# Reordering the streaming of layer 0's remaining modulation weight chunks: load groups, buffer slots, issue waits and the placement of their products in the attention and projection phases

A Trainium2 kernel in raw Bass, reviewed for correctness before it was run.

## The reference

~~~python
import math
import jax, jax.numpy as jnp
from jax import lax
import numpy as np
D_MODEL = 1024
BATCH = 1
SEQ = 256
DEPTH = 4
GRID_W = 64
CTX_LEN = 256
N_MIXERS = 3
N_A = (DEPTH + 2) // 3
N_B = (DEPTH + 1) // 3
N_C = DEPTH // 3
DA_HEADS = 8
DA_HEAD_DIM = D_MODEL // (2 * DA_HEADS)
Q_BLOCK = 128
RET_HEADS = 4
RET_QK_DIM = D_MODEL // RET_HEADS
RET_V_DIM = 2 * RET_QK_DIM
RET_CHUNK = 128
NA_HEADS = 16
NA_HEAD_DIM = D_MODEL // NA_HEADS
NA_KH = 8
NA_KW = 16
FFN_HIDDEN = -(-8 * D_MODEL // (3 * 256)) * 256
ROPE_BASE = 10000.0
EPS = 1e-6
F32 = jnp.float32
kernel_name = 'hybrid_diffattn_retention_natten_prefix_trunk'
def _rms(x):
    x32 = x.astype(F32)
    return x32 * lax.rsqrt(jnp.mean(x32 * x32, axis=-1, keepdims=True) + EPS)
def rms_norm(x, g):
    return (_rms(x) * g.astype(F32)).astype(x.dtype)
def modulate(x, g, shift, scale):
    return rms_norm(x, g) * (1 + scale) + shift
def ada_mod(cond, w, b):
    m = jax.nn.silu(cond) @ w + b
    return [a[:, None, :] for a in jnp.split(m, 6, axis=-1)]
def axial_rope(x, rows, cols):
    d = x.shape[-1]
    f = d // 4
    inv = ROPE_BASE ** (-jnp.arange(f, dtype=F32) / f)
    ang = jnp.concatenate([rows.astype(F32)[:, None] * inv, cols.astype(F32)[:, None] * inv], axis=-1)[:, None, :]
    cos, sin = jnp.cos(ang), jnp.sin(ang)
    x32 = x.astype(F32)
    x1, x2 = x32[..., : d // 2], x32[..., d // 2:]
    return jnp.concatenate([x1 * cos - x2 * sin, x1 * sin + x2 * cos], axis=-1).astype(x.dtype)
def swiglu(h, w_in, w_out):
    a, b = jnp.split(h @ w_in, 2, axis=-1)
    return (jax.nn.silu(a) * b) @ w_out
def _diff_core(q, k, v, lam, scale):
    s = jnp.einsum('bqnd,bknd->bnqk', q, k).astype(F32) * scale
    p = jax.nn.softmax(s, axis=-1)
    b, n, tq, tk = p.shape
    p = p.reshape(b, n // 2, 2, tq, tk)
    a = p[:, :, 0] - lam * p[:, :, 1]
    return jnp.einsum('bhqk,bkhe->bqhe', a.astype(v.dtype), v)
def diff_attention(hx, hz, w_qkv, w_o, lam_p, subln_g, lam_init, rows, cols, need_ctx):
    B, L, D = hx.shape
    H, dh = DA_HEADS, DA_HEAD_DIM
    def qkv(h):
        T = h.shape[1]
        q, k, v = jnp.split(h @ w_qkv, 3, axis=-1)
        return q.reshape(B, T, 2 * H, dh), k.reshape(B, T, 2 * H, dh), v.reshape(B, T, H, 2 * dh)
    qx, kx, vx = qkv(hx)
    qz, kz, vz = qkv(hz)
    qx = axial_rope(qx, rows, cols)
    kx = axial_rope(kx, rows, cols)
    lp = lam_p.astype(F32)
    lam = jnp.exp(jnp.sum(lp[0] * lp[1])) - jnp.exp(jnp.sum(lp[2] * lp[3])) + lam_init
    scale = dh ** -0.5
    k_all = jnp.concatenate([kx, kz], axis=1)
    v_all = jnp.concatenate([vx, vz], axis=1)
    nb = L // Q_BLOCK
    qb = jnp.moveaxis(qx.reshape(B, nb, Q_BLOCK, 2 * H, dh), 1, 0)
    ox = lax.map(lambda qi: _diff_core(qi, k_all, v_all, lam, scale), qb)
    ox = jnp.moveaxis(ox, 0, 1).reshape(B, L, H, 2 * dh)
    def finish(o):
        o = rms_norm(o, subln_g) * (1.0 - lam_init)
        return o.reshape(B, o.shape[1], H * 2 * dh) @ w_o
    out_x = finish(ox)
    out_z = finish(_diff_core(qz, kz, vz, lam, scale)) if need_ctx else None
    return out_x, out_z
def _retention_scan(q, k, v, log_g, S0, inclusive):
    B, T, H, dk = q.shape
    dv = v.shape[-1]
    C = RET_CHUNK
    n = T // C
    def chunks(a):
        return jnp.moveaxis(a.astype(F32).reshape(B, n, C, H, a.shape[-1]), 1, 0)
    idx = jnp.arange(C, dtype=F32)
    diff = idx[:, None] - idx[None, :]
    mask = (diff >= 0) if inclusive else (diff > 0)
    dmat = jnp.where(mask[None], jnp.exp(jnp.maximum(diff, 0.0)[None] * log_g[:, None, None]), 0.0)
    xi = jnp.exp((idx[:, None] + 1.0) * log_g[None, :])
    zeta = jnp.exp((C - 1.0 - idx)[:, None] * log_g[None, :])
    decay_c = jnp.exp(C * log_g)
    def step(S, inp):
        qc, kc, vc = inp
        s = jnp.einsum('bihd,bjhd->bhij', qc, kc) * dmat
        o = jnp.einsum('bhij,bjhe->bihe', s, vc) + jnp.einsum('bihd,bhde->bihe', qc, S) * xi[None, :, :, None]
        S = S * decay_c[None, :, None, None] + jnp.einsum('bjhd,bjhe->bhde', kc * zeta[None, :, :, None], vc)
        return S, o
    S, o = lax.scan(step, S0, (chunks(q), chunks(k), chunks(v)))
    return jnp.moveaxis(o, 0, 1).reshape(B, T, H, dv), S
def retention(hx, hz, w_in, w_o, decay_logit, rows, cols, need_ctx):
    B = hx.shape[0]
    H, dk, dv = RET_HEADS, RET_QK_DIM, RET_V_DIM
    def proj(h):
        T = h.shape[1]
        q, k, v, g = jnp.split(h @ w_in, [H * dk, 2 * H * dk, 2 * H * dk + H * dv], axis=-1)
        return q.reshape(B, T, H, dk), k.reshape(B, T, H, dk) * dk ** -0.5, v.reshape(B, T, H, dv), g
    qx, kx, vx, gx = proj(hx)
    qz, kz, vz, gz = proj(hz)
    qx = axial_rope(qx, rows, cols)
    kx = axial_rope(kx, rows, cols)
    log_g = jax.nn.log_sigmoid(decay_logit.astype(F32))
    S0 = jnp.zeros((B, H, dk, dv), F32)
    def flip(a):
        return a[:, ::-1]
    oz_f, Sz_f = _retention_scan(qz, kz, vz, log_g[0], S0, True)
    ox_f, _ = _retention_scan(qx, kx, vx, log_g[0], Sz_f, True)
    oz_b, Sz_b = _retention_scan(flip(qz), flip(kz), flip(vz), log_g[1], S0, False)
    ox_b, _ = _retention_scan(flip(qx), flip(kx), flip(vx), log_g[1], Sz_b, False)
    def finish(o, g):
        T = o.shape[1]
        o = _rms(o).reshape(B, T, H * dv).astype(g.dtype)
        return (jax.nn.silu(g) * o) @ w_o
    out_x = finish(ox_f + flip(ox_b), gx)
    out_z = finish(oz_f + flip(oz_b), gz) if need_ctx else None
    return out_x, out_z
def neighborhood_attention(hx, hz, w_qkv, w_o, rpb, need_ctx):
    B, L, D = hx.shape
    H, dh = NA_HEADS, NA_HEAD_DIM
    R = L // GRID_W
    W = GRID_W
    kh = min(NA_KH, R)
    kw = NA_KW
    scale = dh ** -0.5
    def qkv(h):
        T = h.shape[1]
        q, k, v = jnp.split(h @ w_qkv, 3, axis=-1)
        return q.reshape(B, T, H, dh), k.reshape(B, T, H, dh), v.reshape(B, T, H, dh)
    qx, kx, vx = qkv(hx)
    qz, kz, vz = qkv(hz)
    kg = kx.reshape(B, R, W, H, dh)
    vg = vx.reshape(B, R, W, H, dh)
    col = jnp.arange(W)
    cs = jnp.clip(col - kw // 2, 0, W - kw)
    col_ok = (col[None, :] >= cs[:, None]) & (col[None, :] < cs[:, None] + kw)
    dc_idx = jnp.clip(col[None, :] - col[:, None] + NA_KW - 1, 0, 2 * NA_KW - 2)
    rpb32 = rpb.astype(F32)
    def row_block(args):
        r, qr = args
        rs = jnp.clip(r - kh // 2, 0, R - kh)
        kb = lax.dynamic_slice_in_dim(kg, rs, kh, axis=1)
        vb = lax.dynamic_slice_in_dim(vg, rs, kh, axis=1)
        dr_idx = rs + jnp.arange(kh) - r + NA_KH - 1
        bias = rpb32[:, dr_idx[:, None, None], dc_idx[None, :, :]]
        bias = jnp.where(col_ok[None, None], bias, -jnp.inf).transpose(0, 2, 1, 3)
        s_lat = jnp.einsum('bqhd,bkwhd->bhqkw', qr, kb).astype(F32) * scale + bias
        s_ctx = jnp.einsum('bqhd,bnhd->bhqn', qr, kz).astype(F32) * scale
        s = jnp.concatenate([s_lat.reshape(B, H, W, kh * W), s_ctx], axis=-1)
        p = jax.nn.softmax(s, axis=-1).astype(vb.dtype)
        p_lat = p[..., : kh * W].reshape(B, H, W, kh, W)
        return (jnp.einsum('bhqkw,bkwhd->bqhd', p_lat, vb)
                + jnp.einsum('bhqn,bnhd->bqhd', p[..., kh * W:], vz))
    qg = jnp.moveaxis(qx.reshape(B, R, W, H, dh), 1, 0)
    ox = lax.map(row_block, (jnp.arange(R), qg))
    out_x = jnp.moveaxis(ox, 0, 1).reshape(B, L, D) @ w_o
    out_z = None
    if need_ctx:
        s = jnp.einsum('bqhd,bkhd->bhqk', qz, kz).astype(F32) * scale
        p = jax.nn.softmax(s, axis=-1).astype(vz.dtype)
        oz = jnp.einsum('bhqk,bkhd->bqhd', p, vz)
        out_z = oz.reshape(B, oz.shape[1], D) @ w_o
    return out_x, out_z
def setup_inputs(seed: int = 0) -> dict:
    key = jax.random.key(seed)
    ks = jax.random.split(key, 24)
    D = D_MODEL
    def nrm(k, shape, s):
        return jax.random.normal(k, shape, F32) * s
    gamma0 = 1.0 - 2.0 ** (-5.0 - jnp.arange(RET_HEADS, dtype=F32))
    decay_base = jnp.log(gamma0) - jnp.log1p(-gamma0)
    ret_in_w = 2 * RET_HEADS * RET_QK_DIM + 2 * RET_HEADS * RET_V_DIM
    return {
        'x': nrm(ks[0], (BATCH, SEQ, D), 1.0),
        'c': nrm(ks[1], (BATCH, D), 1.0),
        'ctx': nrm(ks[2], (BATCH, CTX_LEN, D), 1.0),
        'c_ctx': nrm(ks[3], (D,), 1.0),
        'w_ada': nrm(ks[4], (DEPTH, D, 6 * D), 0.5 * D ** -0.5),
        'b_ada': nrm(ks[5], (DEPTH, 6 * D), 0.02),
        'norm_g': 1.0 + nrm(ks[6], (DEPTH, 2, D), 0.02),
        'ffn_in': nrm(ks[7], (DEPTH, D, 2 * FFN_HIDDEN), D ** -0.5),
        'ffn_out': nrm(ks[8], (DEPTH, FFN_HIDDEN, D), FFN_HIDDEN ** -0.5),
        'final_g': 1.0 + nrm(ks[9], (D,), 0.02),
        'da_w_qkv': nrm(ks[10], (N_A, D, 3 * D), D ** -0.5),
        'da_w_o': nrm(ks[11], (N_A, D, D), D ** -0.5),
        'da_lambda': nrm(ks[12], (N_A, 4, DA_HEAD_DIM), 0.1),
        'da_subln': 1.0 + nrm(ks[13], (N_A, 2 * DA_HEAD_DIM), 0.02),
        'ret_w_in': nrm(ks[14], (N_B, D, ret_in_w), D ** -0.5),
        'ret_w_o': nrm(ks[15], (N_B, RET_HEADS * RET_V_DIM, D), (RET_HEADS * RET_V_DIM) ** -0.5),
        'ret_decay': decay_base[None, None, :] + nrm(ks[16], (N_B, 2, RET_HEADS), 0.1),
        'na_w_qkv': nrm(ks[17], (N_C, D, 3 * D), D ** -0.5),
        'na_w_o': nrm(ks[18], (N_C, D, D), D ** -0.5),
        'na_rpb': nrm(ks[19], (N_C, NA_HEADS, 2 * NA_KH - 1, 2 * NA_KW - 1), 0.02),
    }
def reference(x, c, ctx, c_ctx, w_ada, b_ada, norm_g, ffn_in, ffn_out, final_g,
              da_w_qkv, da_w_o, da_lambda, da_subln,
              ret_w_in, ret_w_o, ret_decay,
              na_w_qkv, na_w_o, na_rpb):
    B, L, D = x.shape
    t = jnp.arange(L)
    rows = t // GRID_W
    cols = t % GRID_W
    z = ctx
    cz = c_ctx[None, :]
    ia = ib = ic = 0
    for li in range(DEPTH):
        kind = li % N_MIXERS
        need_ctx = li < DEPTH - 1
        sh1, sc1, gt1, sh2, sc2, gt2 = ada_mod(c, w_ada[li], b_ada[li])
        zsh1, zsc1, zgt1, zsh2, zsc2, zgt2 = ada_mod(cz, w_ada[li], b_ada[li])
        hx = modulate(x, norm_g[li, 0], sh1, sc1)
        hz = modulate(z, norm_g[li, 0], zsh1, zsc1)
        if kind == 0:
            lam_init = 0.8 - 0.6 * math.exp(-0.3 * li)
            ox, oz = diff_attention(hx, hz, da_w_qkv[ia], da_w_o[ia], da_lambda[ia], da_subln[ia],
                                    lam_init, rows, cols, need_ctx)
            ia += 1
        elif kind == 1:
            ox, oz = retention(hx, hz, ret_w_in[ib], ret_w_o[ib], ret_decay[ib], rows, cols, need_ctx)
            ib += 1
        else:
            ox, oz = neighborhood_attention(hx, hz, na_w_qkv[ic], na_w_o[ic], na_rpb[ic], need_ctx)
            ic += 1
        x = x + gt1 * ox
        x = x + gt2 * swiglu(modulate(x, norm_g[li, 1], sh2, sc2), ffn_in[li], ffn_out[li])
        if need_ctx:
            z = z + zgt1 * oz
            z = z + zgt2 * swiglu(modulate(z, norm_g[li, 1], zsh2, zsc2), ffn_in[li], ffn_out[li])
    return rms_norm(x, final_g)
_drawn_inputs = setup_inputs
def setup_inputs(seed=0):
    import zlib
    import numpy as np
    out = dict(_drawn_inputs(seed))
    spreads = {}
    factors = {'norm_g': 3.697, 'final_g': 7.923, 'da_lambda': 4.369, 'da_subln': 7.722, 'na_rpb': 64.0}
    for name, (base, spread) in spreads.items():
        noise = np.random.default_rng([zlib.crc32(name.encode()), seed]).standard_normal(out[name].shape)
        drawn = base * np.exp(spread * noise) if base else spread * noise
        out[name] = __import__('jax').numpy.asarray(drawn.astype(out[name].dtype))
    for name, factor in factors.items():
        out[name] = (out[name] * factor).astype(out[name].dtype)
    return out
~~~

## The kernel before

This version passed the check below.

Parts that the change does not touch are left out, as marked.

~~~python
import math
from contextlib import ExitStack
import numpy as np
import concourse.bass as bass
from concourse import mybir
F32 = mybir.dt.float32
F32R = mybir.dt.float32r
F16 = mybir.dt.float16
ALU = mybir.AluOpType
ACT = mybir.ActivationFunctionType
AX = mybir.AxisListType
P = 128
D = 1024
KT = D // P
SEQ = 256
CTX = 256
TOK = SEQ + CTX
DEPTH = 4
GRID_W = 64
ROWS = SEQ // GRID_W
HIDDEN = -(-8 * D // (3 * 256)) * 256
JT = HIDDEN // P
DA_HEADS = 8
DA_DIM = D // (2 * DA_HEADS)
RET_HEADS = 4
RET_QK = D // RET_HEADS
RET_V = 2 * RET_QK
ET = RET_V // P
NA_HEADS = 16
NA_KH, NA_KW = 8, 16
NA_DIM = D // NA_HEADS
RPB_W = 2 * NA_KW - 1
RPB_PAD = 2 * GRID_W - 1
MOD = 6 * KT
EPS = 1e-6
WARM = 3
RING = 4
AHEAD = RING
ADA_RING = 2
ADA_FIRST = 2 * KT
ADA_PAIRS = (0, 1, 2, 3, 4, 4, 4, 4)
ADA_GROUPS = ((16, 0, (16, 17, 0, 1, 5, 2)), (22, 1, (6, 3)), (24, 0, (7, 20)), (26, 1, (21, 3)), (28, 0, (7, 20)),
              (30, 1, (21, 3)), (32, 0, (22, 20)), (34, 1, (21,)), (35, 0, (22, 23)), (37, 1, (20, 21)), (39, 0, (22,)))
ADA_MIXER = 40
ADA_VALUES = 3
ADA_TILE = ((0, 1, 1), (0, 0, 2), (1, 1, 2), (1, 1, 2), (1, 1, 2), (1, 2, 2), (1, 2, 2), (1, 2, 2))
ADA_TAIL = (1, 10)
ADA_PROJECT = (1, 1, 1, 0, 0, 0)
LOOPED = 4
ADA_TRIPS = ((10, 4), (1, 0))
RET_HIGHS, RET_LOWS = 13, 11
RET_SPLIT = (8, 9, 12, 10, 11, 13, 14, 15)
OUT_REST = (3, 0, 1, 2, 4, 5)
WIDE = SEQ + 2
OUT_AHEAD = 4
OUT_PARTS = ((0, 4), (4, 2), (6, 2))
HALVES = (slice(0, D // 2), slice(D // 2, D))
V_BANKS = ((0, 1, 2, 3), (6, 7, 4, 5))
LAST_O, LAST_MS = 4, 5
Q_AHEAD = 3
Q_BETWEEN = 2
COLS = (slice(0, SEQ), slice(SEQ, TOK))
MS_BANKS = ((3, 4), (7, 6))
KINDS = [li % 3 for li in range(DEPTH)]
MIXER_UNITS = {0: 4 * KT, 1: RET_HEADS * 12 + 2 * KT, 2: 4 * KT}
FFN_UNITS = 3 * JT
UNITS = sum(MIXER_UNITS[k] + FFN_UNITS for k in KINDS)
def shape_tables():
    t = np.arange(SEQ)
    rows, cols = (t // GRID_W).astype(np.float32), (t % GRID_W).astype(np.float32)
    def angles(f):
        inv = (np.float32(10000.0) ** (-np.arange(f, dtype=np.float32) / np.float32(f))).astype(np.float32)
        return np.concatenate([inv[:, None] * rows, inv[:, None] * cols], 0).astype(np.float32)
    a = angles(DA_DIM // 4)
    half = DA_DIM // 2
    ang = np.stack([a[p % half] for p in range(P)])
    sign = np.array([1.0 if p % DA_DIM < half else -1.0 for p in range(P)], np.float32)[:, None]
    c, s = np.cos(ang), np.sin(ang) * sign
    q = np.float32(DA_DIM ** -0.5)
    da_rope = np.stack([c * q, s * q, c, s], 1).astype(np.float32)
    b = angles(RET_QK // 4)
    ret_rope = np.stack([np.cos(b), np.sin(b)], 1).astype(np.float32)
    key = (np.arange(2)[None, :, None] * P + np.arange(P)[:, None, None])
    qry = np.arange(SEQ)[None, None, :]
    ret_exp = np.stack([np.maximum(qry - key, 0), np.maximum(key - qry, 0),
                        CTX + qry - key, CTX - qry + key], 1).astype(np.float16)
    col = np.arange(GRID_W)
    cs = np.clip(col - NA_KW // 2, 0, GRID_W - NA_KW)
    ok = (col[None, :] >= cs[:, None]) & (col[None, :] < cs[:, None] + NA_KW)
    mask = np.where(ok, 0.0, -3.0e38).astype(np.float32)
    return {"da_rope": da_rope, "ret_rope": ret_rope, "ret_exp": ret_exp,
            "na_mask": np.concatenate([mask, mask], 0), "ident": np.eye(P, dtype=np.float32)}
class Links:
    def __init__(self, eng, sem):
        self.eng, self.sem, self.base, self.n = eng, sem, 0, 0
    def __call__(self, ins):
        self.n += 1
        ins.then_inc(self.sem, 1)
        self.eng.wait_ge(self.sem, self.base + self.n)
    def loop(self, trips, per):
        return _LinkedLoop(self, trips, per)
class _LinkedLoop:
    def __init__(self, links, trips, per):
        self.links, self.trips, self.per = links, trips, per
        self.start = links.n
        self.loop = links.eng.Fori(0, trips)
    def __enter__(self):
        i = self.loop.__enter__()
        self.links.base, self.links.n = i * self.per + self.start, 0
        return i
    def __exit__(self, *error):
        if error[0] is None:
            assert self.links.n == self.per, self.links.n
        self.links.base, self.links.n = 0, self.start + self.trips * self.per
        return self.loop.__exit__(*error)
class Layer:
    def __init__(self, sem, li, first_unit):
        self.li, self.kind, self.par = li, KINDS[li], li % 2
        self.n, self.nf = first_unit, first_unit + MIXER_UNITS[self.kind]
        self.zq = li < DEPTH - 1
        self.W = TOK if self.zq else SEQ
        self.na = self.kind == 2
        self.da = sum(k == 0 for k in KINDS[:li])
        self.banks = 6 if self.zq else 4
        self.groups = (3 if self.zq else 2) * (2 if self.na else 1)
        self.first = (5 if self.kind != 1 else 6) if self.zq else KT
        if self.zq:
            self.half_done = sem(f"half_done_{li}")
        self.v_done = sem(f"v_done_{li}")
        self.s_done = sem(f"s_done_{li}")
        if self.kind != 2:
            self.osq_ready = sem(f"osq_ready_{li}")
            self.oms_done = sem(f"oms_done_{li}")
            self.ors_ready = sem(f"ors_ready_{li}")
        self.y_ready = sem(f"y_ready_{li}")
        self.y_hi_ready = sem(f"y_hi_ready_{li}")
        self.y_lo_ready = sem(f"y_lo_ready_{li}")
        if self.kind == 1:
            self.darg_ready = sem(f"darg_ready_{li}")
            self.dexp_ready = sem(f"dexp_ready_{li}")
            self.rot_ready = sem(f"rot_ready_{li}")
            self.high_ready = sem(f"high_ready_{li}")
            self.low_ready = sem(f"low_ready_{li}")
            self.sT_ready = sem(f"sT_ready_{li}")
            self.o_done = sem(f"o_done_{li}")
            self.silu_g = sem(f"silu_g_{li}")
            self.osum_step = sem(f"osum_step_{li}")
        else:
            self.v_act = sem(f"v_act_{li}")
            self.v_dve = sem(f"v_dve_{li}")
            self.qk_dve = sem(f"qk_dve_{li}")
            self.qk_act = sem(f"qk_act_{li}")
            self.negmax = sem(f"negmax_{li}")
            self.e_ready = sem(f"e_ready_{li}")
            self.a_ready = sem(f"a_ready_{li}")
            self.t_done = sem(f"t_done_{li}")
            self.aT_ready = sem(f"aT_ready_{li}")
            self.vst_ready = sem(f"vst_ready_{li}")
            self.pv_done = sem(f"pv_done_{li}")
        if not self.zq:
            self.shift_high = sem(f"shift_high_{li}")
            self.scaled_ready = sem(f"scaled_ready_{li}")
        self.silu_ready = sem(f"silu_ready_{li}")
        self.u_free = sem(f"u_free_{li}")
        self.u_hi_ready = sem(f"u_hi_ready_{li}")
        self.u_lo_ready = sem(f"u_lo_ready_{li}")
        self.out_done = sem(f"out_done_{li}")
def ada_start(li):
    return ADA_MIXER if li == 0 else MOD * (li + 1)
def ada_last(li):
    return MOD * (li + 2) - ada_start(li) - sum(trips * per for trips, per in ADA_TRIPS)
def first_unit_of(c):
    return c // 2 + 4 * (c % 2) if c < KT else c
def out_bank(L, m):
    return ((7, 6) if L.zq else (6, 7))[m] if m < 2 else OUT_REST[m - 2]
def turned_bank(g, sub):
    return (1, 4, 5)[g] if sub else g
def da_banks(L):
    return (3, 7) if L.zq else (LAST_O, LAST_MS)
def score_order(L):
    return (0, 1, 2, 4, 5, 3) if L.zq and not L.na else tuple(range(L.banks))
def trunk(nc, xT_in, cond_in, weights, ada_w, ada_b, gains, final_g, lam_in, subln_in, decay_in,
          rpb_in, da_rope_in, ret_rope_in, ret_exp_in, na_mask_in, ident_in, out, layers=DEPTH):
    with ExitStack() as ctx:
        def sb(name, shape, dt=F32, at=ctx):
            return at.enter_context(nc.sbuf_tensor(name, shape, dt))
        def sem(name):
            return ctx.enter_context(nc.semaphore(name))
        mod = sb("mod", [P, 2, MOD, 2])
        amp = sb("amp", [P, 2, 2, KT, 2])
        ada_sum = sb("ada_sum", [P, LOOPED, 2])
        bias_ada = sb("bias_ada", [P, DEPTH, MOD])
        gain = sb("gain", [P, DEPTH, 2, KT])
        gain_f = sb("gain_f", [P, KT])
        eps_c = sb("eps_c", [P, 1])
        one_c = sb("one_c", [P, 1])
        ones = sb("ones", [P, P])
        ident = sb("ident", [P, P])
        lam_sum = sb("lam_sum", [P, 2, 2])
        neg_lam = sb("neg_lam", [P, 2])
        subln = sb("subln", [P, 2])
        logit = sb("logit", [P, 2 * RET_HEADS])
        log_g = sb("log_g", [P, 2, RET_HEADS])
        lg_cur = sb("lg_cur", [P, 2])
        open_shift = sb("open_shift", [P, 8])
        w_raw = sb("w_raw", [P, RING, D])
        w_hi = sb("w_hi", [P, RING, D], F32R)
        w_lo = sb("w_lo", [P, RING, D], F32R)
# ... lines 209 to 261 left out
            with ExitStack() as s2:
                ry = sb("ry", [P, RET_HEADS * ET, TOK], F32, s2)
                sb("before_raw_q", [P, 4, TOK], F32, s2)
                rq = sb("rq", [P, 4, TOK], F32, s2)
                sb("before_raw_s", [P, 8, TOK], F32, s2)
                sT = sb("sT", [P, 3, TOK], F32, s2)
            with ExitStack() as s2:
                sb("before_parts", [P, RET_HEADS * ET, TOK], F32, s2)
                rq_hi = sb("rq_hi", [P, 4, TOK], F32R, s2)
                rq_lo = sb("rq_lo", [P, 4, TOK], F32R, s2)
                rv_hi = sb("rv_hi", [P, 4, RET_V], F32R, s2)
                rv_lo = sb("rv_lo", [P, 4, RET_V], F32R, s2)
            ry_lo = sb("ry_lo", [P, RET_HEADS * ET, TOK], F32R, s)
            ry_hi = sb("ry_hi", [P, RET_HEADS * ET, TOK], F32R, s)
            sT_lo = sb("sT_lo", [P, 3, TOK], F32R, s)
            sT_hi = sb("sT_hi", [P, 3, TOK], F32R, s)
            sb("before_tables", [P, 2, TOK], F32, s)
            ret_rope = sb("ret_rope", [P, 2, SEQ], F32, s)
            ret_exp = sb("ret_exp", [P, 4, 2, SEQ], F16, s)
            decay = sb("decay", [P, 2, 2, SEQ], F32, s)
            darg = sb("darg", [P, 2, SEQ], F32, s)
        rpb_skew = nc.dram_tensor("rpb_skew", (NA_HEADS * 7, GRID_W, RPB_PAD), F32, kind="Internal").ap()
        low_banks = ctx.enter_context(nc.psum_tensor("low_banks", [P, 4, TOK], F32))
        high_banks = ctx.enter_context(nc.psum_tensor("high_banks", [P, 4, TOK], F32))
        bank = [low_banks[:, b, :] for b in range(4)] + [high_banks[:, b, :] for b in range(4)]
        def raw_part(L, m):
            return bank[out_bank(L, m)][:, 0:SEQ]
        cond_p = high_banks[:, :, :].rearrange("p (c a) n -> p c (a n)", c=2)
        cond_row = ada_rest[0:1, 4:6, :]
        cond_wide = [low_banks[:, 0:2, :], high_banks[:, 1:3, :]]
        raw_loaded = [sem(f"raw_loaded{r}") for r in range(RING)]
        small_in, table_in = sem("small_in"), sem("table_in")
        x_loaded = [sem(f"x_loaded{i}") for i in range(2)]
        hi_ready, lo_ready, unit_used = sem("hi_ready"), sem("lo_ready"), sem("unit_used")
        ada_loaded = [sem(f"ada_loaded{r}") for r in range(ADA_RING)]
        pair_loaded = [sem(f"pair_loaded{g}") for g in range(5)]
        cond_loaded, cond_spread = sem("cond_loaded"), sem("cond_spread")
        ratio_ready, second_scaled = sem("ratio_ready"), sem("second_scaled")
        rest_loaded = [sem(f"rest_loaded{g}") for g in range(2)]
        ada_done, mod_ready, cond_ready, consts = sem("ada_done"), sem("mod_ready"), sem("cond_ready"), sem("consts")
        dve_own, act_own = sem("dve_own"), sem("act_own")
        small_parts, small_exps = sem("small_parts"), sem("small_exps")
        x_new, sq_ready = (sem("x_new"), sem("z_new")), (sem("x_sq_ready"), sem("z_sq_ready"))
        ssum_step = (sem("x_ssum_step"), sem("z_ssum_step"))
        ms_done, rstd_ready = (sem("x_ms_done"), sem("z_ms_done")), (sem("x_rstd_ready"), sem("z_rstd_ready"))
        norm_t, h_hi_ready = (sem("x_norm_t"), sem("z_norm_t")), (sem("x_h_hi_ready"), sem("z_h_hi_ready"))
        h_ready = (sem("x_h_ready"), sem("z_h_ready"))
        h_full_ready, h_full_used = (sem("x_h_full_ready"), sem("z_h_full_ready")), sem("h_full_used")
        fin_ready, stored = sem("fin_ready"), sem("stored")
        skew_in, skew_out = sem("skew_in"), sem("skew_out")
        bias_in = [sem("bias_in0"), sem("bias_in1")]
        plan = []
        first_unit = 0
        for li in range(layers):
            plan.append(Layer(sem, li, first_unit))
            first_unit += MIXER_UNITS[KINDS[li]] + FFN_UNITS
        UN = first_unit
        SMALL = 16 * 5
        NORMS = 2 * layers
        apart = [0]
        for L in plan:
            apart += [KT - L.first, 4 if L.zq else 0]
        def z_tiles(q):
            return sum(apart[:q])
        mod_flat = mod[:, :, :, :].rearrange("p l a c -> p (l a) c")
        bias_flat = bias_ada[:, :, :].rearrange("p l a -> p (l a)")
        lam_sb = ada_rest[:, 6, 0:8 * DA_DIM].rearrange("p (l a d) -> p l a d", l=2, a=4)
        lam_pr = ada_rest[:, 6, 8 * DA_DIM:12 * DA_DIM].rearrange("p (l a d) -> p l a d", l=2, a=2)
        h_full = ada_rest[:, 7, :].rearrange("p (r n) -> p r n", r=2)
        def ada_slot(i):
            if i < 20:
                return (ada_first[:, i, :] if i < 12 else ada_rest[:, i - 12, :]).rearrange("p (a n) -> p a n", a=4)
            return v_all[:, :, 2 * P * (i - 20):2 * P * (i - 20) + 2 * P]
        def quarters(t):
            return t.rearrange("p (a n) -> p a n", a=4)
        block = ctx.enter_context(nc.Block())
        def gate_buf(e):
            return lnm[:, :] if e % 2 == 0 else darg[:, :, :].rearrange("p a n -> p (a n)")
        @block.sync
        def _(sp):
            def loads(c, i=0, stride=0):
                if c >= UN:
                    return
                r = c % RING
                if c >= KT + RING:
                    sp.wait_ge(lo_ready, i * (2 * stride) + 2 * (c - RING + 1))
                elif c >= RING:
                    sp.wait_ge(unit_used, c - RING + 1)
                sp.dma_start(w_raw[:, r, :], weights[bass.ds(i * stride + first_unit_of(c), 1)]
                             .rearrange("a p n -> (a p) n")).then_inc(raw_loaded[r], 16)
            def load_range(c, end):
                end = min(end, UN)
                while (end - c) % RING:
                    loads(c)
                    c += 1
                if end > c:
                    with sp.Fori(0, (end - c) // RING) as i:
                        for j in range(RING):
                            loads(c + j, i, RING)
            def ada_chunk(a, slot):
                return sp.dma_start(ada_slot(slot), quarters(ada_w[a:a + 1].rearrange("a p n -> (a p) n")))
            def ada_pair(m):
                for j in range(2):
                    ada_chunk(j * KT + m, 2 * m + j).then_inc(pair_loaded[ADA_PAIRS[m]], 16)
            def ada_rest_load(g):
                a, s, slots = ADA_GROUPS[g]
                for j, slot in enumerate(slots):
                    ada_chunk(a + j, slot).then_inc(rest_loaded[s], 16)
            def ada_load(li, r, i, per):
                sp.wait_ge(ada_done, i * per + (r + ada_start(li) - 1))
                sp.dma_start(ada_raw[:, r % 2, :], ada_w[bass.ds(i * per + (r + ada_start(li)), 1)]
                             .rearrange("a p n -> (a p) n")).then_inc(ada_loaded[r % 2], 16)
            sp.dma_start(cond_row, cond_in.unsqueeze(0)).then_inc(cond_loaded, 16)
            for i in range(2):
                sp.dma_start(xT[:, 4 * i:4 * i + 4, :], xT_in[:, 4 * i:4 * i + 4, :]).then_inc(x_loaded[i], 16)
                if i == 0:
                    sp.dma_start(bias_ada[:, :, :], ada_b).then_inc(pair_loaded[0], 16)
                    sp.dma_start(gain[:, :, :, :], gains).then_inc(pair_loaded[0], 16)
            ada_pair(0)
            loads(0)
            loads(1)
            ada_pair(1)
            ada_pair(2)
            sp.dma_start(lam_sb[:, :, :, :], lam_in.partition_broadcast(P)).then_inc(small_in, 16)
            sp.dma_start(logit[:, :], decay_in.partition_broadcast(P)).then_inc(small_in, 16)
            for dst, src in ((subln, subln_in), (ident, ident_in), (gain_f, final_g)):
                sp.dma_start(dst[:, :], src).then_inc(small_in, 16)
            loads(2)
            loads(3)
            for m in range(3, KT):
                ada_pair(m)
            loads(4)
            loads(5)
            sp.wait_ge(ada_done, 6)
            ada_rest_load(0)
            loads(6)
            loads(7)
            sp.wait_ge(ada_done, 8)
            ada_rest_load(1)
            for c in range(KT, KT + RING):
                loads(c)
            at = KT + RING
            load_range(at, 22)
            sp.wait_ge(plan[0].vst_ready, 2)
            sp.wait_ge(ada_done, 22)
            ada_rest_load(2)
            load_range(22, 24)
            sp.wait_ge(plan[0].vst_ready, 4)
            sp.wait_ge(ada_done, 24)
            ada_rest_load(3)
            sp.wait_ge(ada_done, 26)
            ada_rest_load(4)
            load_range(24, 26)
            sp.wait_ge(ada_done, 28)
            ada_rest_load(5)
            load_range(26, 28)
            sp.wait_ge(plan[0].vst_ready, 6)
            sp.wait_ge(ada_done, 30)
            ada_rest_load(6)
            load_range(28, 30)
            sp.wait_ge(ada_done, 32)
            ada_rest_load(7)
            load_range(30, plan[0].nf)
            at = plan[0].nf
            sp.wait_ge(plan[0].vst_ready, KT)
            sp.wait_ge(ada_done, 34)
            ada_rest_load(8)
            sp.wait_ge(ada_done, 35)
            ada_rest_load(9)
            sp.wait_ge(ada_done, 37)
            ada_rest_load(10)
            def bias_load(L, t, slot, reused):
                row = GRID_W * RPB_PAD
                if reused:
                    sp.wait_ge(L.negmax, t * L.banks - L.banks)
                for sub in range(2):
                    for qr in range(ROWS):
                        src = bass.AP(tensor=rpb_skew.tensor, offset=(ROWS - 1 - qr) * row + GRID_W - 1,
                                      ap=[[7 * row, NA_HEADS], [RPB_PAD - 1, GRID_W], [row, ROWS], [1, GRID_W]])
                        lo = GRID_W * (qr % 2)
                        dst = bias[lo:lo + GRID_W, slot, sub, qr // 2, :].rearrange("p (r k) -> p r k", k=GRID_W)
                        sp.dma_start(dst, src[bass.ds(t * 2 + sub, 1)].rearrange("a c r k -> (a c) r k"))\
                          .then_inc(bias_in[slot], 16)
            for L in plan:
                if L.na:
                    load_range(at, L.n + KT + RING)
                    at = L.n + KT + RING
                    for t in range(2):
                        bias_load(L, t, t, False)
                        loads(at)
                        loads(at + 1)
                        at += 2
                    with sp.Fori(0, (KT - 2) // 2) as i:
                        for s in range(2):
                            bias_load(L, i * 2 + (2 + s), s, True)
                            loads(at + 2 * s, i, 4)
                            loads(at + 2 * s + 1, i, 4)
                    at += 2 * (KT - 2)
                if L.li + 1 < layers:
                    load_range(at, L.nf + RING)
                    sp.wait_ge(rstd_ready[0], 2 * L.li + 2)
                    if L.li == 0:
                        sp.wait_ge(skew_out, 16)
                        sp.wait_ge(ada_done, ADA_MIXER)
                    sp.dma_start(cond_l[:, :, :], cond_in.partition_broadcast(P)).then_inc(cond_loaded, 16)
                    at, r = L.nf + RING, 0
                    for trips, per in ADA_TRIPS:
                        with sp.Fori(0, trips) as i:
                            for j in range(RING):
                                loads(at + j, i, RING)
                                for k in range(j * per // RING, (j + 1) * per // RING):
                                    ada_load(L.li, r + k, i, per)
                        at += trips * RING
                        r += trips * per
                    per = ada_last(L.li) // 8
                    for k in range(8):
                        loads(at)
                        for j in range(per):
                            ada_load(L.li, r + k * per + j, 0, 0)
                        at += 1
            load_range(at, UN)
            for i, (m, count) in enumerate(OUT_PARTS):
                sp.wait_ge(fin_ready, i + 1)
                sp.dma_start(out[:, m:m + count, :], xT[:, m:m + count, 0:SEQ if layers == DEPTH else TOK])\
                    .then_inc(stored, 16)
            sp.wait_ge(stored, 16 * len(OUT_PARTS))
        @block.gpsimd
        def _(pool):
            nc.gpsimd.memset(ones[:, :], 1.0).then_inc(consts, 1)
            nc.gpsimd.memset(eps_c[:, :], EPS).then_inc(consts, 1)
            nc.gpsimd.memset(one_c[:, :], 1.0).then_inc(consts, 1)
            pool.sem_inc(lo_ready, 2 * KT)
            with pool.Fori(0, (UN - KT) // RING) as i:
                for r in range(RING):
                    for j, part in enumerate(HALVES):
                        pool.wait_ge(hi_ready, i * (2 * RING) + (2 * KT + 2 * r + j + 1))
                        nc.gpsimd.tensor_tensor(out=w_lo[:, r, part], in0=w_raw[:, r, part], in1=w_hi[:, r, part],
                                                op=ALU.subtract).then_inc(lo_ready, 1)
        @block.tensor
        def _(pe):
            def mm(dst, lhsT, rhs, start, stop, **kw):
                return nc.tensor.matmul(dst, lhsT, rhs, start=start, stop=stop, **kw)
            def three(dst, stat, mov, start, stop, **kw):
                mm(dst, stat[0], mov[0], start, False, **kw)
                mm(dst, stat[0], mov[1], False, False, **kw)
                return mm(dst, stat[1], mov[0], False, stop, **kw)
            def weight(slot, a, b):
                r = slot % RING
                return w_hi[:, r, a:b], w_lo[:, r, a:b]
            def first(n):
                pe.wait_ge(lo_ready, n * 2 + 1)
            def take(n):
                pe.wait_ge(lo_ready, n * 2 + 2)
            def unit(n, slot, dst, src, W, k0=0, start=True, stop=True, tiles=range(KT), at=0):
                if tiles[0] < KT // 2:
                    first(n)
                for k in tiles:
                    if k == max(KT // 2, tiles[0]):
                        take(n)
                    last = three(dst[:, at:W], weight(slot, k * P, k * P + P),
                                 (src[0][:, k0 + k, at:W], src[1][:, k0 + k, at:W]),
                                 start and k == 0, stop and k == KT - 1)
                return last
            H = (h_hi, h_lo)
            def last_square_sum(q):
                pe.wait_ge(ssum_step[0], KT * (q + 1) - 1)
                b = bank[MS_BANKS[q % 2][0]][:, COLS[0]]
                mm(b, ones[:, :], ssum[:, COLS[0]], True, False)
                pe.wait_ge(sq_ready[0], KT * (q + 1))
                mm(b, ones[:, :], tmp[:, 1, COLS[0]], False, True).then_inc(ms_done[0], 1)
                pe.sem_inc(ssum_step[0], 1)
            def rows(slot, banks, c, tiles, q=None):
                for k in tiles:
                    if q is not None:
                        pe.wait_ge(h_ready[c], q * KT + k + 1)
                    for g, b in enumerate(banks):
                        last = three(b[:, COLS[c]], weight(slot + g, k * P, k * P + P),
                                     (h_hi[:, k, COLS[c]], h_lo[:, k, COLS[c]]), k == 0, k == KT - 1)
                return last
            def opening_unscaled(n, q):
                front, rear = range(KT // 2), range(KT // 2, KT)
                def by_high(slot, banks):
                    for k in front:
                        pe.wait_ge(h_ready[0], q * KT + k + 1)
                        for g, b in enumerate(banks):
                            hi = weight(slot + g, k * P, k * P + P)[0]
                            mm(b[:, 0:WIDE], hi, h_hi[:, k, 0:WIDE], k == 0, False)
                            mm(b[:, 0:WIDE], hi, h_lo[:, k, 0:WIDE], False, False)
                def by_low(slot, banks):
                    for k in front:
                        for g, b in enumerate(banks):
                            mm(b[:, 0:WIDE], weight(slot + g, k * P, k * P + P)[1], h_hi[:, k, 0:WIDE], False, False)
                def whole(slot, banks):
                    for k in rear:
                        pe.wait_ge(h_ready[0], q * KT + k + 1)
                        for g, b in enumerate(banks):
                            last = three(b[:, 0:WIDE], weight(slot + g, k * P, k * P + P),
                                         (h_hi[:, k, 0:WIDE], h_lo[:, k, 0:WIDE]), False, k == KT - 1)
                    last.then_inc(unit_used, 2)
                for u in (0, 2):
                    banks = bank[u:u + 2]
                    pe.wait_ge(hi_ready, (n + u + 1) * 2 + 2)
                    by_high(n + u, banks)
                    if u == 0:
                        last_square_sum(q)
                    first(n + u + 1)
                    by_low(n + u, banks)
                    take(n + u + 1)
                    whole(n + u, banks)
            def opening(n, q):
                front, rear = range(KT // 2), range(KT // 2, KT)
                first(n + 1)
                rows(n, bank[0:2], 0, front, q)
                first(n + 3)
                if q % 2 and z_tiles(q + 1) > z_tiles(q) + 2:
                    pe.wait_ge(x_new[1], z_tiles(q + 1) - 2)
                rows(n + 2, bank[2:4], 0, front)
                rows(n, bank[0:2], 0, rear, q)
                square_sum(q, 1)
                take(n + 3)
                rows(n + 2, bank[2:4], 0, rear)
                rows(n, bank[0:2], 1, range(KT), q).then_inc(unit_used, 2)
                rows(n + 2, bank[2:4], 1, range(KT)).then_inc(unit_used, 2)
            def square_sum(q, c):
                pe.wait_ge(ssum_step[0], KT * (q + 1))
                if c and z_tiles(q + 1):
                    pe.wait_ge(ssum_step[1], z_tiles(q + 1))
                mm(bank[MS_BANKS[q % 2][c]][:, COLS[c]], ones[:, :], ssum[:, COLS[c]], True, True).then_inc(ms_done[c], 1)
            def value_blocks(L, slot, blocks, k, half=0):
                for tb in blocks:
                    last = three(bank[V_BANKS[half][tb]][:, :], tuple(t[:, k, tb * P:tb * P + P] for t in H),
# ... lines 593 to 795 left out
            def project(L, q, last_turn, last_weighted, last_mean_square):
# ... lines 797 to 833 left out
                else:
                    pe.wait_ge(L.y_ready, RET_HEADS * ET + 2)
                    n = L.n + 12 * RET_HEADS
                    R = (ry_hi, ry_lo)
# ... lines 838 to 913 left out
            def ffn(L, q):
# ... lines 915 to 934 left out
                for half in range(2):
                    banks = bank[4 * half:4 * half + 4]
                    if half and ada:
                        pe.wait_ge(ada_done, MOD * (li + 2))
                    def step(n_at, slot, k_at, begin, signal):
                        first(n_at)
# ... lines 941 to 1009 left out
        def _(act):
# ... lines 1011 to 1148 left out
            def attention(L):
# ... lines 1150 to 1219 left out
                def tile_da(t, c, i, place):
                    if place:
                        if L.li == 0 and place == 1:
                            act.wait_ge(ada_done, 18)
                        exps(t - 1, range(1 if place >= 2 else 0, L.banks))
                        value_rows(t - 1)
# ... lines 1226 to 1450 left out
        def _(dve):
            own = Links(dve, dve_own)
            V = nc.vector
# ... lines 1454 to 1460 left out
            def ada_product(r, w, cond, dump):
                for c in range(2):
                    last = V.scalar_tensor_tensor(out=dump, in0=w, scalar=1.0, in1=cond[:, c, :], op0=ALU.mult,
                                                  op1=ALU.mult, accum_out=ada_sum[:, r, c:c + 1])
                    if c == 0:
                        own(last)
                last.then_inc(ada_done, 1)
            def ada_sums(at, a, count):
                own(V.tensor_tensor(out=mod_flat[:, bass.ds(at, count), :], in0=ada_sum[:, 0:count, :],
                                    in1=bias_flat[:, bass.ds(a, count)].unsqueeze(2).to_broadcast([P, count, 2]),
                                    op=ALU.add))
            def first_pair(m, between=None):
                for j in range(2):
                    if j == 0:
                        dve.wait_ge(pair_loaded[ADA_PAIRS[m]], 32 * ADA_PAIRS.count(ADA_PAIRS[m]) if m else 64)
                    for c in range(2):
# ... lines 1477 to 1481 left out
                        if c == 0:
                            own(last)
                            if j == 0 and m:
                                between()
                    last.then_inc(ada_done, 1)
                    dve.wait_ge(ada_done, 2 * m + j + 1)
                parts = mod[:, 0, :, :].rearrange("p (a k) c -> p a k c", k=KT)
                biases = bias_ada[:, 0, :].rearrange("p (a k) -> p a k", k=KT)
# ... lines 1490 to 1493 left out
            def last_pair(c, between):
# ... lines 1495 to 1497 left out
                for j in range(2):
# ... lines 1499 to 1503 left out
                    else:
                        last.then_inc(ada_done, 1)
                        dve.wait_ge(ada_done, 2 * m + j + 1)
                    if j == 0:
                        between()
# ... lines 1509 to 1514 left out
            def rest_products(count):
                for p in range(turn[0], turn[0] + count):
# ... lines 1517 to 1528 left out
                    else:
                        last.then_inc(ada_done, 1)
                        dve.wait_ge(ada_done, a + 1)
                        if row == LOOPED - 1:
                            ada_sums(a - row, a - row, LOOPED)
# ... lines 1534 to 1539 left out
            def modulation(la):
                dve.wait_ge(ada_done, MOD * (la + 1))
                amplitudes(la, 0)
                amplitudes(la, 1).then_inc(mod_ready, 1)
# ... lines 1544 to 1745 left out
            def attention(L, e0):
# ... lines 1747 to 1844 left out
                if L.li == 0:
                    V.memset(rpb_rows[:, :], 0.0).then_inc(small_parts, 1)
                    for t in range(KT):
                        tile_da(t, min(t, 1), ADA_TILE[t])
                else:
                    tile_da(0, 0)
# ... lines 1851 to 1861 left out
            def project(L, q):
                e0 = KT * q
                if L.kind != 1:
                    n = L.n + 3 * KT
                    if L.li == 0:
                        rest_products(ADA_PROJECT[0])
                    if not L.zq:
                        dve.wait_ge(L.shift_high, 1)
# ... lines 1870 to 1881 left out
                    for m in range(L.first):
                        dve.wait_ge(unit_used, n + m + 1)
                        residual(L, 2, bank[out_bank(L, m)], m, L.W)
                        if L.li == 0:
                            if m:
                                add_square(e0 + m, (m - 1) % 2, L.W)
                            rest_products(ADA_PROJECT[m + 1])
                        elif m < KT - 1:
                            add_square(e0 + m + 1, m % 2, L.W)
# ... lines 1891 to 1995 left out
            def ffn(L, e0):
# ... lines 1997 to 2002 left out
                def ada_units(i, r0, per, first, count):
                    for k in range(first, first + count):
                        r = r0 + k
                        dve.wait_ge(ada_loaded[r % 2], i * (8 * per) + 16 * ((ada_start(li) - ADA_MIXER + r) // 2 + 1))
                        ada_product(k - first, ada_raw[:, r % 2, :], cond_p, dump)
                        dve.wait_ge(ada_done, i * per + (r + 1 + ada_start(li)))
                    ada_sums(i * per + (at + r0 + first), i * per + (ada_start(li) + r0 + first), count)
                def hidden(i, j0, r0, per):
# ... lines 2011 to 2156 left out
def kernel(layers=DEPTH, **inputs):
# ... lines 2158 to 2176 left out
    args = [nc.dram_tensor(k, v.shape, mybir.dt.from_np(v.dtype), kind="ExternalInput").ap()
            for k, v in arrays.items()]
    W = SEQ if layers == DEPTH else TOK
    out = nc.dram_tensor("out_x", (P, KT, W), F32, kind="ExternalOutput").ap()
# ... lines 2181 to 2185 left out
~~~

## The change

Modulation chunks 34 to 39 of layer 0 are now all in single-chunk load groups. Each is issued as soon as the buffer slot it reuses has been consumed, so more loads are in flight while the Vector engine works through the products. The fourth slot carved out of `v_all` (slot 23) is used as soon as its value columns are free. The products are also moved between the three places of each attention tile and the projection, with their total number unchanged.

~~~diff
--- before.py
+++ after.py
@@ -39,14 +39,15 @@
 ADA_RING = 2
 ADA_FIRST = 2 * KT
 ADA_PAIRS = (0, 1, 2, 3, 4, 4, 4, 4)
 ADA_GROUPS = ((16, 0, (16, 17, 0, 1, 5, 2)), (22, 1, (6, 3)), (24, 0, (7, 20)), (26, 1, (21, 3)), (28, 0, (7, 20)),
-              (30, 1, (21, 3)), (32, 0, (22, 20)), (34, 1, (21,)), (35, 0, (22, 23)), (37, 1, (20, 21)), (39, 0, (22,)))
+              (30, 1, (21, 3)), (32, 0, (22, 20)), (34, 1, (21,)), (35, 0, (23,)), (36, 1, (22,)), (37, 0, (20,)),
+              (38, 1, (21,)), (39, 0, (23,)))
 ADA_MIXER = 40
 ADA_VALUES = 3
-ADA_TILE = ((0, 1, 1), (0, 0, 2), (1, 1, 2), (1, 1, 2), (1, 1, 2), (1, 2, 2), (1, 2, 2), (1, 2, 2))
+ADA_TILE = ((0, 1, 1), (0, 0, 2), (1, 3, 0), (1, 3, 0), (1, 3, 0), (1, 3, 0), (1, 3, 1), (1, 3, 1))
 ADA_TAIL = (1, 10)
-ADA_PROJECT = (1, 1, 1, 0, 0, 0)
+ADA_PROJECT = (1, 1, 1, 1, 0, 0)
 LOOPED = 4
 ADA_TRIPS = ((10, 4), (1, 0))
 RET_HIGHS, RET_LOWS = 13, 11
 RET_SPLIT = (8, 9, 12, 10, 11, 13, 14, 15)
@@ -418,19 +419,22 @@
             sp.wait_ge(plan[0].vst_ready, 6)
             sp.wait_ge(ada_done, 30)
             ada_rest_load(6)
             load_range(28, 30)
-            sp.wait_ge(ada_done, 32)
+            sp.wait_ge(ada_done, 31)
             ada_rest_load(7)
             load_range(30, plan[0].nf)
             at = plan[0].nf
             sp.wait_ge(plan[0].vst_ready, KT)
+            ada_rest_load(8)
+            sp.wait_ge(ada_done, 33)
+            ada_rest_load(9)
             sp.wait_ge(ada_done, 34)
-            ada_rest_load(8)
+            ada_rest_load(10)
             sp.wait_ge(ada_done, 35)
-            ada_rest_load(9)
-            sp.wait_ge(ada_done, 37)
-            ada_rest_load(10)
+            ada_rest_load(11)
+            sp.wait_ge(ada_done, 36)
+            ada_rest_load(12)
             def bias_load(L, t, slot, reused):
                 row = GRID_W * RPB_PAD
                 if reused:
                     sp.wait_ge(L.negmax, t * L.banks - L.banks)
~~~

## The check

The check is the build for the chip, then a run in the instruction-level simulator with its race detector on. The run must end, and the outputs must be finite and agree with the reference within bounds. The ways it can end:

A. it passes
B. a data race: two accesses to the same memory (SBUF, PSUM or DRAM) that nothing orders, a PSUM bank conflict among them
C. a semaphore race: a wait that different increments can meet, or an increment or clear that is not ordered with a wait and can change what the wait sees
D. deadlock or hang: instructions wait on each other for ever, whether the build finds the cycle, the simulator stops, or the run times out
E. NaN or inf turns up in an output or on the way
F. wrong values: finite, but they differ from the reference by more than the check allows
G. a read of memory that was never written or still holds another tile's data, or an access out of bounds
H. the build refuses the kernel: no space, an operand or instruction that the hardware rules do not allow, or a check of the builder such as low-precision accumulation
I. the chip stops the program with an error

## The review, before the run

**Product count.** Each `rest_products` step appears to be half a chunk, since `ada_done` rises only in the `else` branch with `a + 1`. Chunks 16 to 39 therefore need 48 steps.
- Before: `ADA_VALUES` 3, tiles 31, `ADA_TAIL` 11, project 3, which is 48.
- After: 3 + 30 + 11 + 4 = 48.
- The last step moves from m=1 to m=2 of the projection loop. That is still inside `range(L.first)` with `first` = 5, and ahead of the `ada_done >= ADA_MIXER` wait on the sync queue.

**Slot reuse (WAR).** Each new wait checked against the previous user of the slot:
- Chunk 34 into slot 21, last held by 30: needs `ada_done` 31, waits 31.
- Chunk 35 into slot 23, fresh `v_all` columns for tiles 6 and 7: needs `vst_ready` 8, waits `KT`.
- Chunk 36 into slot 22, held by 32: needs 33, waits 33.
- Chunk 37 into slot 20, held by 33: needs 34, waits 34.
- Chunk 38 into slot 21, held by 34: needs 35, waits 35.
- Chunk 39 into slot 23, held by 35: needs 36, waits 36.

All the data slots are exactly protected.

**Deadlock.** Every changed wait on the sync queue is equal to or earlier than the old one.
- Chunk 24 starts at step 16 (tile 4, second place), chunk 26 at step 20 (tile 5, second place) and chunk 32 at step 32 (tile 7, third place). These are the same places as before.
- `ada_done` 31 is now reached at step 29, in the second place of tile 7. Directly behind it sit the load of chunk 34 and the loads of units 30 and 31.
- The activation engine's `ada_done` 18 wait depends on step 3, in tile 0, which is unchanged.

No cycle found.

**Completion semaphores.** This place deserves the least trust. There are still only two, `rest_loaded = [sem(f"rest_loaded{g}") for g in range(2)]`, and the groups alternate between them. The old schedule issued group g+2 only after group g had been consumed. For example, group 8 (s=0) waited for `ada_done` 34, when chunks 32 and 33 were done. Group 9 (s=1) waited for 35, when chunk 34 was done. The new waits follow slots only:
- Group 7 (chunk 34, s=1) is issued at `ada_done` 31. Group 5 was fully waited for when chunk 30 began, so this one is safe if the wait covers the whole group.
- Group 8 (chunk 35, s=0) follows `vst_ready` 8 with no wait on chunks 32 and 33 of group 6. It is ordered only if tile 7's `vst_ready` comes after step 32 on the Vector engine. The lines shown do not settle that.
- Group 9 (chunk 36, s=1) is issued at `ada_done` 33, which is after step 33. The Vector engine first needs group 7 at step 36. Nothing shows that chunk 34 has landed when chunk 36 starts.
- Group 10 at 34 has the same relation to group 8, group 11 at 35 to group 9, and group 12 at 36 to group 10.

In numbers, `rest_loaded[1]` stands at 16·(2+2+2) = 96 after group 5. The wait for chunk 34 is for 112. With chunks 34 and 36 both outstanding, either DMA's increments, or a mix of both, can raise it to 112. The wait for chunk 35 on `rest_loaded[0]`, 192 to 208, can likewise be met by chunk 37.

The Trainium skill's DMA page says that two in-flight DMAs sharing a semaphore can fill each other's count, and that one queue does not order their completions. The rest of the kernel respects this: `raw_loaded` has one per ring slot, `ada_loaded` alternates only after consumption, and `pair_loaded` waits for full totals.

The first DMA probably lands first in the simulated timing, so wrong numbers are unlikely. A happens-before detector still has no edge from chunk 34's completion to chunk 36's issue. Depending on how it reports this, it could instead appear as a data race on the slot. The change would pass only if the detector treats one queue's completions as ordered.

**Other.** Shapes, dtypes and indices are untouched. Slot 23 is a valid `v_all` slice, columns 768 to 1023. `ada_sums` still fires on the fourth row of each four chunks. No new operand form is introduced.

Chances: A 16%, B 7%, C 69%, D 3%, E 1%, F 2%, G 1%, H 1%, I 0%.

Forecast: C

## The result

The version failed with a semaphore race.

~~~text
SemaphoreRace: DVE (I-13011) waits for semaphore $123 rest_loaded1 >= 112, which can be met by SP (I-198) (incremented it to 112) and also by SP (I-206) (incremented it to 128): on hardware the wait may pass after either.
~~~

## The repair

A later version passed the same check. Against the failing version:

~~~diff
--- before.py
+++ after.py
@@ -34,20 +34,19 @@
 MOD = 6 * KT
 EPS = 1e-6
 WARM = 3
 RING = 4
 AHEAD = RING
 ADA_RING = 2
 ADA_FIRST = 2 * KT
 ADA_PAIRS = (0, 1, 2, 3, 4, 4, 4, 4)
 ADA_GROUPS = ((16, 0, (16, 17, 0, 1, 5, 2)), (22, 1, (6, 3)), (24, 0, (7, 20)), (26, 1, (21, 3)), (28, 0, (7, 20)),
-              (30, 1, (21, 3)), (32, 0, (22, 20)), (34, 1, (21,)), (35, 0, (23,)), (36, 1, (22,)), (37, 0, (20,)),
-              (38, 1, (21,)), (39, 0, (23,)))
+              (30, 1, (21, 3)), (32, 0, (22, 20)), (34, 1, (21,)), (35, 0, (22, 23)), (37, 1, (20, 21)), (39, 0, (22,)))
 ADA_MIXER = 40
 ADA_VALUES = 3
 ADA_TILE = ((0, 1, 1), (0, 0, 2), (1, 3, 0), (1, 3, 0), (1, 3, 0), (1, 3, 0), (1, 3, 1), (1, 3, 1))
 ADA_TAIL = (1, 10)
 ADA_PROJECT = (1, 1, 1, 1, 0, 0)
 LOOPED = 4
 ADA_TRIPS = ((10, 4), (1, 0))
 RET_HIGHS, RET_LOWS = 13, 11
 RET_SPLIT = (8, 9, 12, 10, 11, 13, 14, 15)
@@ -414,32 +413,29 @@
             ada_rest_load(4)
             load_range(24, 26)
             sp.wait_ge(ada_done, 28)
             ada_rest_load(5)
             load_range(26, 28)
             sp.wait_ge(plan[0].vst_ready, 6)
             sp.wait_ge(ada_done, 30)
             ada_rest_load(6)
             load_range(28, 30)
-            sp.wait_ge(ada_done, 31)
+            sp.wait_ge(ada_done, 32)
             ada_rest_load(7)
             load_range(30, plan[0].nf)
             at = plan[0].nf
             sp.wait_ge(plan[0].vst_ready, KT)
+            sp.wait_ge(ada_done, 34)
             ada_rest_load(8)
-            sp.wait_ge(ada_done, 33)
+            sp.wait_ge(ada_done, 35)
             ada_rest_load(9)
-            sp.wait_ge(ada_done, 34)
+            sp.wait_ge(ada_done, 37)
             ada_rest_load(10)
-            sp.wait_ge(ada_done, 35)
-            ada_rest_load(11)
-            sp.wait_ge(ada_done, 36)
-            ada_rest_load(12)
             def bias_load(L, t, slot, reused):
                 row = GRID_W * RPB_PAD
                 if reused:
                     sp.wait_ge(L.negmax, t * L.banks - L.banks)
                 for sub in range(2):
                     for qr in range(ROWS):
                         src = bass.AP(tensor=rpb_skew.tensor, offset=(ROWS - 1 - qr) * row + GRID_W - 1,
                                       ap=[[7 * row, NA_HEADS], [RPB_PAD - 1, GRID_W], [row, ROWS], [1, GRID_W]])
                         lo = GRID_W * (qr % 2)
~~~

## Which parts matter

Each of these was run through the same check:

- only the part of the repair at lines 43 to 44 (from `(30, 1, (21, 3)), (32, 0, (22, 20)), (34, 1, (21,)), (35, 0, (23,)), (`) of the failing version: was refused by the build ("IndexError: tuple index out of range /   line 2184, in kernel: trunk(nc, *args, out, layers=layers) /   line 340, in trunk: @block.sync")
- only the part of the repair at lines 423 to 423 (from `sp.wait_ge(ada_done, 31)`) of the failing version: failed with a semaphore race, as before
- only the part of the repair at lines 428 to 436 (from `ada_rest_load(8)`) of the failing version: deadlocked ("DeadlockException: Deadlock detected! / simulate(): machine quiescent with 43 timeline(s) still parked — deadlock: /   core 0 I-10173: parked on SemWait { wait: SyncWait { sync_type: semaphore, id: 132, ant_name: Some("x_new"), wait_mode: sem_ge_imm, wait_value: Some(9), wait_reg: None }, receive_overhead_ns: 8 }")
- the repair without its part at lines 43 to 44 (from `(30, 1, (21, 3)), (32, 0, (22, 20)), (34, 1, (21,)), (35, 0, (23,)), (`) of the failing version: deadlocked ("DeadlockException: Deadlock detected! / simulate(): machine quiescent with 43 timeline(s) still parked — deadlock: /   core 0 I-10173: parked on SemWait { wait: SyncWait { sync_type: semaphore, id: 132, ant_name: Some("x_new"), wait_mode: sem_ge_imm, wait_value: Some(9), wait_reg: None }, receive_overhead_ns: 8 }")
- the repair without its part at lines 423 to 423 (from `sp.wait_ge(ada_done, 31)`) of the failing version: passed the check
- the repair without its part at lines 428 to 436 (from `ada_rest_load(8)`) of the failing version: was refused by the build ("IndexError: tuple index out of range /   line 2184, in kernel: trunk(nc, *args, out, layers=layers) /   line 340, in trunk: @block.sync")

## Why

**The counts.** The new `ADA_GROUPS` puts chunks 22-23, 26-27, 30-31, 34, 36 and 38 on `rest_loaded[1]`. At 16 per chunk the totals are 32, 64, 96, 112, 128 and 144. So the wait for `>= 112` is the one for chunk 34. By these totals, I-198 is chunk 34's DMA and I-206 is chunk 36's.

**The fault.** The sync queue issues chunk 36 after `sp.wait_ge(ada_done, 33)` and `ada_rest_load(9)`. `ada_done` reaches a + 1 when chunk a's products are finished, so 33 means chunk 32 is done.

The Vector engine takes up chunk 34 only after chunk 33, that is, after `ada_done` reaches 34. At 33 it cannot yet have passed its wait for 112. Both DMAs may then be in flight on one semaphore, and either can raise it to 112. The wait protects the reuse of slot 22, last held by chunk 32. It does not show that chunk 34's transfer was consumed.

The later singles repeat the pattern:
- Chunk 37 is issued at 34, but the wait for chunk 35 on `rest_loaded[0]` comes after 35.
- Chunk 38 is issued at 35, but the wait for chunk 36 comes after 36.
- Chunk 39 is issued at 36, but the wait for chunk 37 comes after 37.

The tool's message names only the wait for chunk 34.

**The repair.** It restores pairs: 35-36 on `rest_loaded[0]`, 37-38 on `rest_loaded[1]`, then 39 alone.
- Group 8 is issued at `ada_done` 34, after chunks 32-33 were consumed.
- Group 9 is issued at 35, after chunk 34.
- Group 10 is issued at 37, after chunks 35-36.

Each group thus starts only when the previous group on its semaphore has been waited for and used. That adds the missing order, so it is a cure.

**What the runs decide.**
- The repair without line 423 passed. Issuing chunk 34 at 31 raised no race there, which fits group 5's wait covering the whole group, so that 96 has been waited for once chunk 30 is done (the lines with that wait are left out). The step from 31 to 32 has nothing to do with the fault, and alone it left the race as before.
- Lines 43 to 44 and 428 to 436 together are therefore enough, and neither works alone. The table without the calls leaves `ada_rest_load(11)` on an 11-entry tuple, which is the `IndexError`.
- The calls without the table leave 13 groups, of which only 0 to 10 are issued, so chunks 38 and 39 are never loaded. If each product step is half a chunk, 3 + 30 + 11 = 44 steps finish chunk 37. The next step, `rest_products(ADA_PROJECT[0])`, opens chunk 38. It stands in code before the residual loop, so the Vector engine would wait there for a load that no line of the sync queue issues. An instruction parked on `x_new` 9 fits an engine waiting further on for the first residual of that projection.
- The new `ADA_TILE` and `ADA_PROJECT` stay in the passing version, so moving the products is not to blame.

**Not settled.** Because calls and table must match, no run separates the regrouping from the later waits. Keeping the 13 groups and issuing chunks 35, 36, 37, 38 and 39 at `ada_done` 33, 35, 36, 37 and 38 should also order them (not run). Whether chunk 35, issued with no new `ada_done` wait, also raced with group 6 is not shown, since the lines that place `vst_ready` are left out.

## On a chip

It could do harm: per the Trainium skill's DMA page, two DMAs in flight on one semaphore can fill each other's count, and stale data was observed that way on trn2. The Vector engine could then start chunk 34's products while part of slot 21 still holds chunk 30, giving wrong modulation values. How often the timing would allow it is not shown.

## The review in hindsight

The review named the cause, the semaphore and the value 112 before the run, and chose the right letter. The deciding step was to stop at neither the slot-reuse table, where every wait is exact, nor the earlier-or-equal argument against deadlock. It asked what else the old waits had ordered, and found that they followed the previous group on the same semaphore, while "The new waits follow slots only".

It then compared when chunk 36 is issued (33) with when the Vector engine first needs chunk 34, and totalled `rest_loaded[1]` to 96 and 112.

It cleared group 7 at 31 under the condition that the wait covers the whole group, and the run without line 423 bears that out. It left group 8 open because the lines shown do not place `vst_ready`, and the runs do not settle it either.

## What to carry to other kernels

When loads are issued earlier, check two orders separately: that the buffer slot is free, and that the previous transfer on the same completion semaphore has been waited for. A wait exact for the slot can be too early for the semaphore. With semaphores used in turn, write the running total after each group and check that the next issue on that semaphore follows the consumer's wait for the previous total. When a table of groups changes length, check that the calls that walk it change too: here a mismatch either failed the build or deadlocked.
